# A change to a kernel

A Trainium2 kernel in Tile. Each change is traced through the code before it is run; then its result is given, and at the end why.

## The inputs

From the reference program:

~~~python
D_MODEL = 1024
BATCH = 1
SEQ = 512
DEPTH = 1
GRID_W = 64
CTX_LEN = 256
HG_HEADS = 4
HG_HEAD_DIM = 128
HG_WIDTH = HG_HEADS * HG_HEAD_DIM
DN_HEADS = 4
DN_HEAD_DIM = 128
DN_WIDTH = DN_HEADS * DN_HEAD_DIM
MIX_WIDTH = HG_WIDTH + DN_WIDTH
HG_CHUNK = 32
DN_CHUNK = 64
CONV_SIZE = 3
N_GROUPS = 4
EXPERTS_PER_GROUP = 4
N_EXPERTS = N_GROUPS * EXPERTS_PER_GROUP
TOP_K_IN_GROUP = 2
EXPERT_FF = 512
NORM_EPS = 1e-6
IN_SPLITS = [HG_WIDTH] * 5 + [DN_WIDTH] * 4 + [DN_HEADS] * 4
IN_COLS = sum(IN_SPLITS)
DEPTH_2 = 2
HEAD_DIM = 64
ROPE_THETA = 10000.0
Q_BLOCK = 128
EPS = 1e-6
N_MOD = 6
DIFF_HEADS = 4
DIFF_QK_DIM = HEAD_DIM
DIFF_V_DIM = 2 * HEAD_DIM
GQA_Q_HEADS = 8
GQA_KV_HEADS = 2
GQA_GROUP = GQA_Q_HEADS // GQA_KV_HEADS
ATTN_IN = DIFF_HEADS * (4 * DIFF_QK_DIM + DIFF_V_DIM) + (GQA_Q_HEADS + 2 * GQA_KV_HEADS) * HEAD_DIM
ATTN_OUT = DIFF_HEADS * DIFF_V_DIM + GQA_Q_HEADS * HEAD_DIM
SGU_DIM = D_MODEL
SGU_GROUPS = 4
SGU_CHUNK = 128
FFN_DIM = 2816
CONV_W = 3
def setup_inputs(seed=0):
    out = dict(first_inputs(seed))
    for name, value in second_inputs(seed + 1).items():
        if name != "x":
            out[name + "_2"] = value
    return out
def setup_inputs(seed=0):
    import zlib
    import numpy as np
    out = dict(_drawn_inputs(seed))
    spreads = {}
    factors = {'ctx': 3.984,
     'c_ctx': 6.634,
     'norm1_w': 7.722,
     'norm2_w': 6.238,
     'hg_norm_w': 8.0,
     'dn_norm_w': 8.0,
     'b_group': 8.0,
     'b_expert': 29.238,
     'final_norm_w': 2.741,
     'diff_lq1_2': 22.328,
     'diff_lq2_2': 3.477,
     'diff_lk2_2': 2.988,
     'diff_subln_2': 13.068,
     'gqa_q_norm_2': 8.0,
     'gqa_k_norm_2': 8.0,
     'sgu_b_s_2': 7.483,
     'ffn_conv_b_2': 19.026,
     'ffn_norm_2': 3.804,
     'diff_lk1_2': 8.0,
     'sgu_v_norm_2': 6.918}
    for name, (base, spread) in spreads.items():
        noise = np.random.default_rng([zlib.crc32(name.encode()), seed]).standard_normal(out[name].shape)
        drawn = base * np.exp(spread * noise) if base else spread * noise
        out[name] = jnp.asarray(drawn.astype(out[name].dtype))
    for name, factor in factors.items():
        out[name] = (out[name] * factor).astype(out[name].dtype)
    return out
~~~

## The kernel

This version passes the check below. Parts that the changes do not touch are left out, as marked.

~~~python
import math
from contextlib import ExitStack, contextmanager
from itertools import chain
import numpy as np
import concourse.bass as bass
import concourse.tile as tile
from concourse.bass import ds
from concourse import mybir
F32 = mybir.dt.float32
F32R = mybir.dt.float32r
BF16 = mybir.dt.bfloat16
I32 = mybir.dt.int32
# ... lines 13 to 16 left out
AX = mybir.AxisListType
PSUM = bass.MemoryType.PSUM
P = 128
D = 1024
KD = 8
T = 512
TC = 256
EPS = 1e-6
FFN = 2816
def const_arrays():
    cst = {}
    cst["ident"] = np.eye(P, dtype=np.float32)
    i = np.arange(P)
    cst["lt"] = (i[:, None] < i[None, :]).astype(np.float32)
    cst["le"] = (i[:, None] <= i[None, :]).astype(np.float32)
    cst["gt"] = (i[:, None] > i[None, :]).astype(np.float32)
    cst["ge"] = (i[:, None] >= i[None, :]).astype(np.float32)
    cst["neg0"] = np.where(i[None, :] > i[:, None], np.float32(-1e30), np.float32(0))
    cst["neg1"] = np.where(i[None, :] < i[:, None], np.float32(-1e30), np.float32(0))
    cst["prio"] = np.tile(np.array([4, 3, 2, 1], np.float32), (P, 1))
    cst["part"] = i[:, None].astype(np.float32)
    cst["tok"] = (i[:, None] + np.arange(4)[None, :] * P - T).astype(np.float32)
    cst["cand"] = np.tile(np.arange(64, dtype=np.float32) + 1, (P, 1))
    cst["iota"] = np.tile(i.astype(np.float32), (P, 1))
    names, cols, off = {}, [], 0
    for k, v in cst.items():
        v = v.reshape(P, -1)
        names[k] = (off, v.shape[1])
        cols.append(v)
        off += v.shape[1]
    return names, np.ascontiguousarray(np.concatenate(cols, axis=1), dtype=np.float32)
CST_NAMES, CST = const_arrays()
def rope_tables():
    inv = (np.float32(10000.0) ** (-np.arange(16, dtype=np.float32) / np.float32(16))).astype(np.float32)
    tok = np.arange(T)
    ang = np.concatenate([(tok // 64)[:, None].astype(np.float32) * inv,
                          (tok % 64)[:, None].astype(np.float32) * inv], axis=1).astype(np.float32)
    cos, sin = np.cos(ang), np.sin(ang)
    toks = lambda a: a.reshape(4, P, -1).transpose(1, 0, 2)
    return np.concatenate([toks(a).reshape(P, -1) for a in (np.repeat(cos, 2, axis=1), sin, -sin)], axis=1)
ROPE = np.ascontiguousarray(rope_tables(), dtype=np.float32)
def mixer_masks():
    u = np.arange(P)[:, None]
    t = np.arange(P)[None, :]
    ha = np.zeros((P, 2, 8, P), np.float32)
    sm = np.zeros((P, 2, 8, P), np.float32)
    for l in range(7):
        b = 64 >> l
        mid = t // (2 * b) * (2 * b) + b
        ha[:, 0, l] = np.where(t >= mid, (u >= mid) & (u <= t), (u > t) & (u < mid))
        ha[:, 1, l] = np.where(t < mid, (u >= t) & (u < mid), (u >= mid) & (u < t))
        same = u // (2 * b) == t // (2 * b)
        sm[:, 0, l] = same & (u < mid) & (t >= mid)
        sm[:, 1, l] = same & (u >= mid) & (t < mid)
    ha[:, 0, 7] = u <= t
    ha[:, 1, 7] = u >= t
    sm[:, :, 7] = np.eye(P, dtype=np.float32)[:, None, :]
    return ha.reshape(P, -1), sm
HA, SM = mixer_masks()
SB = np.ascontiguousarray(SM.sum(axis=1)[:, :7].reshape(P, -1))
SM = np.ascontiguousarray(SM[:, :, 2:7].reshape(P, -1))
VEC_ROWS = [
    ("c", 8), ("c_ctx", 8), ("c_2", 8), ("c_ctx_2", 8), ("norm1_w", 8), ("norm2_w", 8),
    ("final_norm_w", 8), ("mix_norm_2", 16), ("ffn_norm_2", 16), ("final_norm_2", 8),
    ("b_mod", 48), ("ada_b_2", 96), ("dn_conv_w", 108), ("ffn_conv_b_2", 88), ("ffn_conv_w_2", 264), ("sgu_b_s_2", 4),
]
VEC_OFF = {}
_o = 0
for _n, _r in VEC_ROWS:
    VEC_OFF[_n] = _o
    _o += _r
VEC_COLS = _o
def vec_layout(inputs):
    return np.concatenate([np.asarray(inputs[n]).reshape(-1, P) for n, _ in VEC_ROWS]).T
def feature_major(a):
    return np.asarray(a)[0].T.reshape(KD, P, -1).transpose(1, 0, 2)
def router_layout(inputs):
    w = np.zeros((P, KD, 32), np.float32)
    for n, o in (("w_group", 0), ("w_expert", 4)):
        a = np.asarray(inputs[n])[0].reshape(KD, P, -1).transpose(1, 0, 2)
# ... lines 97 to 106 stand in the diff
                active.append(part)
        turn += 1
        for part in list(active[::-1] if newest else active):
            if next(part, active) is active:
                active.remove(part)
        next(fill or iter(()), None)
    for _ in fill or ():
        pass
def side_by_side(*parts):
    parts = list(parts)
    while parts:
        parts = [p for p in parts if next(p, p) is not p]
        yield
def half_speed(steps):
    for _ in steps:
        yield
        yield
def weight_units():
    cols = lambda n, width=256: [((c, width),) for c in range(0, n, width)]
    rows8 = lambda cs: [(0, KD, c) for c in cs]
    wide = lambda starts: [(k, 4, ((c, 512),)) for c in starts for k in (0, 4)]
    out = [(k, 4, ((0, 256),)) for k in (0, 4)] + rows8(cols(D)[1:])
    mod = [(k, 4, c) for c in cols(6 * D, 512) for k in (0, 4)]
    up = []
    for f0 in (0, 11):
        for f in range(f0, f0 + 10, 2):
            up += [((f * P, 256),), ((FFN + f * P, 256),)]
        f = f0 + 10
        up.append(((f * P, P), (FFN + f * P, P)))
    heads = [((1536 + P * i, P), (2048 + P * i, P)) for i in range(4)]
    return {"w_mod": mod, "ada_w_2": mod, "w_out": out, "attn_w_out_2": out, "sgu_w_out_2": out,
            "w_in": rows8(cols(1024) + cols(4096)[10:] + heads + [((4624 - P, P),)]) + wide(range(1024, 2560, 512)) + wide([4096]),
            "attn_w_in_2": rows8(cols(2304)[8:]) + wide(range(0, 2048, 512)),
            "sgu_w_in_2": rows8(cols(1536)[4:]) + wide([0, 512, 1536]),
            "w_gate": [(k, 4, ((0, 512),)) for k in (0, 4)], "w_up": [(k, 4, ((0, 512),)) for k in (0, 4)],
            "w_down": [(k, 2, ((0, D),)) for k in (0, 2)], "ffn_w_up_2": rows8(up),
            "ffn_w_down_2": [(f + k, n, c) for f in (0, 11) for c in cols(D) for k, n in ((0, 8), (8, 3))]}
UNITS, UNIT_AT = weight_units(), {}
for _n, _us in UNITS.items():
    _o = 0
    for _k0, _nk, _cs in _us:
        UNIT_AT[_n, _k0, _nk, _cs] = _o
        _o += P * _nk * sum(c[1] for c in _cs)
def unit_layout(name, a):
    a = np.asarray(a)
    a = a.reshape(-1, *a.shape[-2:])
    out = []
    for k0, nk, cs in UNITS[name]:
        u = np.concatenate([a[:, k0 * P:(k0 + nk) * P, c:c + n] for c, n in cs], axis=2)
        out.append(u.reshape(len(a), nk, P, -1).transpose(0, 2, 1, 3).reshape(len(a), -1))
    return np.concatenate(out, axis=1)
class Weights:
    def __init__(self, aps, name, i=0, k=0):
        self.aps, self.name, self.i, self.k = aps, name, i, k
    def rows(self, k):
        return Weights(self.aps, self.name, self.i, self.k + k)
    def at(self, k0, nk, cols):
        o = UNIT_AT[self.name, self.k + k0, nk, tuple(cols)]
        s = slice(o, o + P * nk * sum(c[1] for c in cols))
        a = self.aps[self.name]
        if isinstance(self.i, int):
            return a[self.i, s].rearrange("(p c) -> p c", p=P)
        return a[ds(self.i, 1), s].rearrange("e (p c) -> (e p) c", p=P)
NG = 4
class Kern:
    def __init__(self, ctx, tc, aps):
        self.tc, self.nc, self.aps = tc, tc.nc, aps
        pool = lambda name, bufs, **k: ctx.enter_context(tc.tile_pool(name=name, bufs=bufs, **k))
        self.cp = pool("cp", 1)
        self.wp = pool("wp", 2)
        self.sp = pool("sp", 2)
        self.ps = pool("ps", 3, space=PSUM)
        self.scope = self.side = None
        self.nunit = self.npiece = 0
        self.rawx = self.rawo = None
        self.early = []
        self.split_on = [(None, None)]
    @contextmanager
    def phase(self, mm=0, split=4, raw=None):
        outer = self.scope, self.rawx
# ... lines 187 to 201 left out
    def pool(self, name, bufs=1, **k):
        return self.scope.enter_context(self.tc.tile_pool(name=name, bufs=bufs, side=self.side, **k))
    def split(self, hi, lo, src, hi_eng=None, lo_eng=None):
        nc = self.nc
        if hi_eng is None:
            nc.scalar.copy(hi, src)
# ... lines 208 to 210 left out
    def consts(self):
        nc = self.nc
        cst = self.cp.tile([P, CST.shape[1]], F32, name="cst")
        self.ident = cst[:, 0:P]
# ... lines 215 to 248 left out
    def silu_cols(self, name, name2):
# ... lines 250 to 252 left out
        for j, nme in enumerate((name, name2)):
# ... lines 254 to 256 left out
    def matvec_steps(self, cc, w, bias, out, chunks, pool=None, bufs=2, mm=False):
        nc = self.nc
        todo = iter([(ch, half) for ch in chunks for half in range(2)])
# ... lines 260 to 263 left out
            raw = (pool or self.wp).tile([P, 2048], F32, name="wraw", bufs=bufs).rearrange("p (k c) -> p k c", c=512)
            self.loaded = nc.sync.dma_start(raw.rearrange("p k c -> p (k c)"), w.at(half * 4, 4, [(ch * 512, 512)]))
            return raw
        raws = [load() for _ in range(bufs)]
        yield
        for ch in chunks:
# ... lines 270 to 279 left out
            nc.scalar.copy(ev, pt)
            yield
            tr = bank([P, 4, P])
            for s in range(4):
                nc.tensor.transpose(tr[:, s, :], ev[:, s * P:s * P + P], self.ident)
# ... lines 285 to 287 left out
            nc.vector.tensor_add(out[:, ch * 4:ch * 4 + 4, :], red,
                                 bias[:, ch * 4:ch * 4 + 4].unsqueeze(2).to_broadcast([P, 4, 2]))
            yield
    def matvec_on_dve(self, pool, cc, w, bias, out, chunks, nk=2, bufs=3):
        nc = self.nc
        for ch in chunks:
# ... lines 294 to 305 left out
            for s in range(4):
                nc.tensor.transpose(p[:, s, :], acc[:, s * P:s * P + P], self.ident)
# ... lines 308 to 329 left out
    def msq(self, accs, j0, nt, eps=EPS):
# ... lines 331 to 333 left out
        for i, a in enumerate(accs):
# ... lines 335 to 343 left out
    def spread(self, r):
        nt = r.shape[1]
        b = self.ps.tile([P, nt, P], F32, name="aux", tag="aux")
        for j in range(nt):
            self.nc.tensor.transpose(b[:, j, :], r[:, j:j + 1].to_broadcast([P, P]), self.ident)
# ... lines 349 to 369 left out
    def norm_mod(self, h, src, bs, w, mod, jsh, jsc, r):
# ... lines 371 to 374 left out
        with self.phase():
            tp = self.pool("nm", 4)
            for i, b in enumerate(bs):
# ... lines 378 to 386 left out
    def scale_by(self, x, bs, w):
        for i, b in enumerate(bs):
# ... lines 389 to 401 left out
                self.wp.tile([P, 2048], F32, name="wraw", bufs=2)
# ... lines 403 to 427 left out
    def gemm_feat(self, w, k0, nk, cols, h, t, halves=False):
        hhi, hlo = h
        ncb = sum(c[1] for c in cols) // P
        ps = [self.mmp.tile([P, t], F32, name="mm") for _ in range(ncb)]
# ... lines 432 to 440 left out
    def out_proj(self, w, ahis, alos, x, gate, last=True, lead=None):
        nk_all = len(ahis)
        acc, bs = None, []
        for oc in range(4):
            p = [self.mmp.tile([P, T], F32, name="mm") for _ in range(2)]
            pieces = lead if lead and oc == 0 else \
                ((k0 + kp, m, whi, wlo) for k0 in range(0, nk_all, 8)
                 for kp, m, whi, wlo in self.unit(w, k0, min(8, nk_all - k0), [(oc * 256, 256)]))
            halves = (slice(0, 256), slice(256, 512)) if last and oc == 3 else (slice(0, T),)
            if len(halves) > 1:
                pieces = list(pieces)
            for ts in halves:
# ... lines 453 to 458 left out
                for cb in range(2):
                    ob = oc * 2 + cb
                    self.residual(x, gate, ob, p[cb][:, ts], ts)
                    if last:
# ... lines 463 to 512 left out
    def to_feature(self, blocks, nt, h, w, done=()):
        nc = self.nc
        his, los, lead = [], [], []
        hhi, hlo = h
        for b, src in enumerate(blocks):
            if b % 4 == 0:
                lead += [(b + kp, m, whi, wlo) for kp, m, whi, wlo in self.unit(w.rows(b), 0, 4, [(0, 256)])]
            p = src
            if b not in done:
                p = self.ps.tile([P, nt, P], F32, name="aux", tag="aux")
                for j in range(nt):
                    nc.tensor.transpose(p[:, j, :], src[:, j, :], self.ident)
# ... lines 525 to 529 left out
        return his, los, lead
    def proj_feat(self, w, c0, ncb, hs):
        for h, t, evac in hs:
            for cb, p in enumerate(self.gemm_feat(w, 0, KD, [(c0, ncb * P)], h, t)):
# ... lines 534 to 537 left out
    def forget_into(self, pool, p, k, lf=None, hi=None, lo=None):
        nc = self.nc
        f = pool.tile([P, 2, 256], F32, name="lff", bufs=2)
        nc.scalar.copy(f, p)
# ... lines 542 to 551 left out
    def hg_first(self, cp, hc, h, w, t, s0):
        nc = self.nc
        v = cp.tile([P, 2, 512], F32, name="cv")
        for d in range(2):
# ... lines 556 to 571 left out
            for half in range(2 - 2 * d):
                def ev(dst):
                    def f(j, ps):
                        nc.scalar.copy(dst[:, j:j + 2, half * 256:half * 256 + 256], ps)
# ... lines 576 to 585 left out
    def hg_gates(self, pool, h, w, t, ox):
# ... lines 587 to 592 left out
        self.tok_into(ox, h, w, 1024, AF.Silu)
        yield
        self.gate_weight(pool, ox, "hg_norm_w")
    def hg_prep(self, pool, h, w, t, heads):
        nc = self.nc
        self.exp_ln()
        for hd in range(4):
# ... lines 600 to 603 left out
            yield from self.proj_tok_steps(w, [(1536 + P * hd, P), (2048 + P * hd, P)], h, 4, lambda j, ps:
                                           self.forget_into(pool, ps, at(kd, j), None, at(hl[0], j), at(hl[1], j)))
            for d in range(2):
                p = self.ps.tile([P, 4, P], F32, name="aux", tag="aux")
                for c in range(4):
                    nc.tensor.transpose(p[:, c, :], kd[:, c, d, :], self.ident)
                nc.scalar.copy(kq[:, 2 * d, :], p.rearrange("p a b -> p (a b)"))
# ... lines 611 to 630 left out
    def gate_weight(self, pool, g, name):
        nc = self.nc
        w = pool.tile([P, P], F32, name="hosq")
        nc.gpsimd.dma_start(w, self.aps[name][0:1, :].partition_broadcast(P))
        for j in range(4):
            gj = g[:, j, :].rearrange("p (h e) -> p h e", e=P)
            nc.gpsimd.tensor_mul(gj, gj, w.unsqueeze(1).to_broadcast([P, 4, P]))
# ... lines 638 to 647 left out
    def hg_core(self, ready, s0, ox, fill=None):
# ... lines 649 to 658 left out
        def head(h):
            if h not in heads:
# ... lines 661 to 664 left out
                for c in range(4):
                    nc.scalar.mul(v["att"][:, c, :], self.ident, v["dg"][:, c:c + 1])
            return heads[h]
        def finish(h):
            v = head(h)
            sq = cp.tile([P, 4, 2, P], F32, name="hss", bufs=1)
            for i in range(4):
                for d in range(2):
                    s, c = s0[:, d, h, :], i if d == 0 else 3 - i
                    nc.scalar.copy(sq[:, c, d, :], s)
# ... lines 675 to 679 left out
            po = self.ps.tile([P, 4, P], F32, name="aux", tag="aux")
            for c in range(4):
                nc.tensor.matmul(po[:, c, :], v["att"][:, c, :], v["v"][:, c, :], start=True, stop=False)
                for d in range(2):
                    nc.tensor.matmul(po[:, c, :], v["ec"][d][:, c * P:c * P + P], sq[:, c, d, :], start=False, stop=d == 1)
            self.head_out(cp, po, ox[:, :, h * P:h * P + P])
        def unit(h, pair, l0):
# ... lines 687 to 690 left out
            for d in range(2):
# ... lines 692 to 705 left out
                if l0 == 6:
                    nc.vector.tensor_copy(v["g"][d][:, pair * 2:pair * 2 + 2].unsqueeze(2),
# ... lines 708 to 718 left out
            for l in ls:
                nc.vector.copy_predicated(v["att"][:, pair * 2:pair * 2 + 2, :],
                                          sb[:, l, :].unsqueeze(1).to_broadcast([P, 2, P]), psm[:, l - l0])
            if pair and l0 == 6:
                yield from finish(h)
        in_turn((unit(h, pair, l0) for h in range(4) for pair in range(2) for l0 in (0, 2, 4, 6)), 4, 1, fill)
    def dn_ab(self, pool, ab, nt):
# ... lines 726 to 735 left out
        nc.vector.tensor_add(x, ab[:, :, 8:16], rows[:, 1, :].unsqueeze(1).to_broadcast(sh))
# ... lines 737 to 742 left out
        nc.vector.scalar_tensor_tensor(la, t, -1.0, rows[:, 0, :].unsqueeze(1).to_broadcast(sh),
# ... lines 744 to 747 left out
        for i, m in enumerate((self.c["le"], self.c["ge"], self.c["gt"], self.c["lt"], self.ones)):
# ... lines 749 to 761 left out
    def proj_ab(self, pool, w, h, t):
# ... lines 763 to 766 left out
        def ev(cb, p):
            nc.scalar.copy(tmp, p)
        self.proj_feat(w, 4624 - P, 1, [(h, t, ev)])
        p = self.ps.tile([P, nt, P], F32, name="aux", tag="aux")
        for j in range(nt):
            nc.tensor.transpose(p[:, j, :], tmp[:, j * P:j * P + P], self.ident)
        nc.vector.tensor_copy(ab, p[:, :, P - 16:])
        return ab
    def conv_tok(self, pool, dst, y, blk, nt, norm, scale=1.0):
# ... lines 776 to 778 left out
        for j in range(nt):
            nc.tensor.transpose(p[:, j, :], y[:, j * P:j * P + P], self.ident)
        if not norm:
            nc.scalar.copy(dst, p)
# ... lines 783 to 790 left out
        nc.vector.tensor_mul(dst, p, ss.unsqueeze(2).to_broadcast([P, nt, P]))
# ... lines 792 to 821 left out
    def back_feature(self, dst, src, nt):
        nc = self.nc
        for h in range(4):
            p = self.ps.tile([P, nt, P], F32, name="aux", tag="aux")
            for j in range(nt):
                nc.tensor.transpose(p[:, j, :], src[:, j, h * P:h * P + P], self.ident)
            nc.scalar.copy(dst[:, h, :], p.rearrange("p a b -> p (a b)"))
    DN_BUFS = {"r": 3, "e": 4, "a": 4, "at": 4, "ti": 4, "xi": 4, "y": 4, "xf": 3, "tb": 3, "res": 3, "qk": 2,
               "kd": 2, "vb": 2, "vn": 2, "oc": 1, "kkc": 4, "qkc": 4}
    def dn_chunk(self, pool, d, c, x, ab, s, po, finish=None, zero=False, last=False):
        nc = self.nc
        inc, exc = self.incs[d], self.c["lt" if d else "gt"]
        d4 = slice(4 * d, 4 * d + 4)
        full, hb = [P, 4, P], lambda ap: ap.unsqueeze(2).to_broadcast([P, 4, P])
        flat = lambda t: t.rearrange("p h s -> p (h s)")
        v4 = lambda t: t[:, c, :].rearrange("p (h e) -> p h e", e=P)
        cs = slice(c * P, c * P + P)
        tile_ = lambda n, dt=F32: pool.tile(full, dt, name="dn" + n, bufs=self.DN_BUFS[n])
        aux = lambda: self.ps.tile(full, F32, name="aux", tag="aux")
        mmt = lambda: self.mmp.tile(full, F32, name="mm")
        def mm4(p, l, r, start=True, stop=True):
            for h in range(4):
                nc.tensor.matmul(p[:, h, :], l[:, h, :], r[:, h, :], start=start, stop=stop)
        def tr4(p, src):
            for h in range(4):
                nc.tensor.transpose(p[:, h, :], src[:, h, :], self.ident)
        def set_blocks(dst, d, l, p, n):
            b = 64 >> l
            for o in range(0, P, 2 * b):
                rows, cols = slice(o + d * b, o + d * b + b), slice(o + b - d * b, o + 2 * b - d * b)
                (nc.scalar.copy if n else nc.vector.tensor_copy)(dst[rows, :, cols], p[rows, :, cols])
        eng = nc.vector if po is None else nc.gpsimd
        p = aux()
        for i, l in enumerate(("lah", "lal")):
            r = tile_("r", F32R)
            eng.tensor_mul(r, exc.unsqueeze(1).to_broadcast(full), hb(ab[l].bitcast(F32)[:, c, d4]))
            nc.tensor.matmul(flat(p), inc, flat(r), start=i == 0, stop=False)
        nc.tensor.matmul(p, self.identb, self.neg[:, d, :].unsqueeze(1).to_broadcast(full), start=False, stop=True)
        e = tile_("e")
        nc.scalar.activation(e, p, AF.Exp)
        a = tile_("a")
        eng.tensor_mul(a, exc.unsqueeze(1).to_broadcast(full), hb(ab["nbeta"][:, c, d4]))
        yield
        if ("kk", c) not in x:
            for n, l in (("kk", "kT"), ("qk", "qT")):
                if l in x:
                    p = mmt()
                    mm4(p, x[l][:, :, cs], x["kT"][:, :, cs])
                    dst = pool.tile(full, F32, name=f"dn{n}c", bufs=self.DN_BUFS[n + "c"])
                    x[n, c] = [dst] * 2
                    nc.scalar.copy(dst, p)
        nc.vector.tensor_mul(a, a, e)
        nc.vector.tensor_mul(a, a, x["kk", c][0])
        yield
        p = aux()
        tr4(p, a)
        at = tile_("at", F16)
        id16 = self.ident16.unsqueeze(1).to_broadcast(full)
        mt = lambda l: self.smask[:, 1 - d, l - 2, :].unsqueeze(1).to_broadcast(full)
        mx = lambda l: self.smask[:, d, l - 2, :].unsqueeze(1).to_broadcast(full)
        ti, xi = tile_("ti", F16), tile_("xi", F16)
        with self.tc.issue_after(nc.scalar.copy(at, p).ins):
            nc.scalar.copy(xi, id16)
        nc.scalar.copy(ti, id16)
        nc.vector.copy_predicated(xi, mx(6), at)
        nc.vector.copy_predicated(ti, mt(6), a)
        after_a = nc.gpsimd.tensor_sub(a, a, self.ident.unsqueeze(1).to_broadcast(full))
        for l in range(5, -1, -1):
            yield
            p = aux()
            mm4(p, at, ti)
            y = tile_("y", F16)
            nc.scalar.copy(y, p)
            pz = mmt()
            mm4(pz, y, xi)
            pt = mmt()
            mm4(pt, xi, y)
            if l == 0:
                xf, tb = tile_("xf"), tile_("tb", BF16)
                nc.scalar.copy(xf, xi)
                nc.scalar.copy(tb, ti)
                ti, xi = tb, xf
            if l < 2:
                set_blocks(xi, d, l, pz, 0)
                set_blocks(ti, 1 - d, l, pt, 1)
            else:
                nc.vector.copy_predicated(xi, mx(l), pz)
                nc.vector.copy_predicated(ti, mt(l), pt)
        for i in range(2):
            yield
            p = mmt()
            nc.tensor.matmul(p, self.identb, self.identb.unsqueeze(1).to_broadcast(full), start=True, stop=False)
            for h in range(4):
                nc.tensor.matmul(p[:, h, :], a[:, h, :], xf[:, h, :], start=False, stop=h == 3)
            res = tile_("res", BF16)
            nc.scalar.copy(res, p)
            p = mmt()
            mm4(p, tb, res)
            nc.vector.tensor_add(xf, xf, p)
        yield
        if po is not None:
            nc.gpsimd.tensor_mul(e, e, x["qk", c][d])
            p = aux()
            tr4(p, e)
            qk = tile_("qk")
            nc.scalar.copy(qk, p)
        kd, vb = tile_("kd"), tile_("vb")
        with self.tc.issue_after(after_a.ins):
            nc.gpsimd.tensor_mul(vb, v4(x["v"]), hb(ab["beta"][:, c, d4]))
            if not last:
                self.after = nc.gpsimd.tensor_mul(kd, v4(x["k"]), hb(ab["kd"][:, c, d4])).ins
        yield
        if not zero:
            p = mmt()
            mm4(p, x["kT"][:, :, cs], s)
            for h in range(4):
                nc.vector.scalar_tensor_tensor(vb[:, h, :], p[:, h, :], ab["nkb"][:, c, 4 * d + h:4 * d + h + 1],
                                               vb[:, h, :], op0=ALU.mult, op1=ALU.add)
            yield
        p = mmt()
        mm4(p, xf, vb)
        vn = tile_("vn")
        nc.scalar.copy(vn, p)
        yield
        if po is not None:
            p = mmt()
            mm4(p, x["qT"][:, :, cs], s)
            p2 = mmt()
            mm4(p2, qk, vn)
            o = tile_("oc")
            for h in range(4):
# ... lines 953 to 959 stand in the diff
        p = mmt()
        mm4(p, kd, vn)
        if zero:
            nc.scalar.copy(s, p)
            return
        for h in range(4):
            nc.vector.scalar_tensor_tensor(s[:, h, :], s[:, h, :], ab["gt"][:, c, 4 * d + h:4 * d + h + 1], p[:, h, :],
                                           op0=ALU.mult, op1=ALU.add)
    def dn_consts(self, pool):
        nc = self.nc
        self.identb = pool.tile([P, P], BF16, name="identb")
        nc.vector.tensor_copy(self.identb, self.ident)
        self.ident16 = pool.tile([P, P], F16, name="ident16")
        nc.vector.tensor_copy(self.ident16, self.ident)
        self.neg = pool.tile([P, 2, P], BF16, name="neg")
        for d in range(2):
            nc.vector.tensor_copy(self.neg[:, d, :], self.c[f"neg{d}"])
        self.incs = [pool.tile([P, P], F32R, name="m" + k) for k in ("le", "ge")]
        for m, k in zip(self.incs, ("le", "ge")):
            nc.vector.tensor_copy(m, self.c[k])
        self.smask = pool.tile([P, 2, 5, P], U8, name="smask")
        nc.gpsimd.dma_start(self.smask.rearrange("p d l t -> p (d l t)"), self.aps["sm"])
    def dn_ctx(self, ap, tp, hc, w, spilled):
        nc = self.nc
        x = {n: tp.tile([P, 2, 512], F32, name="c" + n) for n in ("k", "v")}
        x["kT"] = tp.tile([P, 4, TC], F32, name="ckT")
        self.dnrows = rows = ap.tile([P, 2, 8], F32, name="dnr")
        for i, n in enumerate(("dn_a_log", "dn_dt_bias")):
            nc.gpsimd.dma_start(rows[:, i, :], self.aps[n].rearrange("o d h -> o (d h)").partition_broadcast(P))
        self.exp_ln()
        nc.scalar.activation(rows[:, 0, :], rows[:, 0, :], AF.Exp)
        self.cab = self.dn_ab(ap, self.proj_ab(tp, w, hc, TC), 2)
        yield
        for i, n in ((1, "k"), (2, "v")):
            yield from self.dn_conv(tp, w, hc, TC, i, x[n], False)
        self.back_feature(x["kT"], x["k"], 2)
        for n in x:
            nc.sync.dma_start(spilled[n], x[n])
    def dn_proj(self, st, h, w, ox, spilled):
        nc = self.nc
        xc = {n: st.tile(list(spilled[n].shape), F32, name="dnc_" + n) for n in ("k", "v", "kT")}
        x = {n: st.tile([P, 4, 512], F32, name="dn_" + n) for n in ("k", "v", "qT", "kT")}
        with self.phase():
            tp = self.pool("dnt", 1)
            ab = self.dn_ab(st, self.proj_ab(tp, w, h, T), 4)
            x["q"] = tp.tile([P, 4, 512], F32, name="dn_q")
            for i, n in ((1, "k"), (0, "q"), (2, "v")):
                for _ in self.dn_conv(tp, w, h, T, i, x[n], True):
                    self.split_on = [(None, nc.gpsimd)]
                if i < 2:
                    self.back_feature(x[n + "T"], x[n], 4)
            for n in xc:
                nc.sync.dma_start(xc[n], spilled[n])
            self.tok_into(ox, h, w, 4096, AF.Silu)
        return xc, x, ab
    def dn_core(self, op, xc, x, ab, s0, ox, fill=None):
        nc = self.nc
        cp = self.pool("dnk", 1)
        o = op.tile([P, 4, 4, P], F32, name="dno")
        def finish(c):
# ... lines 1020 to 1028 stand in the diff
                c = i if d == 0 else 3 - i
# ... lines 1030 to 1036 stand in the diff
        nc.vector.tensor_reduce(m, v, axis=AX.X, op=ALU.max)
        r = pool.tile([P, 4, n], F32, name=name + "r")
        nc.vector.tensor_tensor(r, v, m.unsqueeze(2).to_broadcast([P, 4, n]), op=ALU.is_equal)
        nc.vector.tensor_mul(r, r, self.c["prio"].unsqueeze(1).to_broadcast([P, 4, n]))
        rm = pool.tile([P, 4], F32, name=name + "rm")
        nc.vector.tensor_reduce(rm, r, axis=AX.X, op=ALU.max)
        o = pool.tile([P, 4, n], F32, name=name + "o")
        nc.vector.tensor_tensor(o, r, rm.unsqueeze(2).to_broadcast([P, 4, n]), op=ALU.is_equal)
        return m, o
    def slot_onehot(self, pool, posm, name, bufs=2):
        nc = self.nc
        n = posm.shape[2]
        oh = pool.tile([P, 4, n, P], F32R, name=name + "oh", bufs=bufs)
        for e in range(n):
            nc.vector.tensor_tensor(oh[:, :, e, :], self.c["iota"].unsqueeze(1).to_broadcast([P, 4, P]),
                                    posm[:, :, e:e + 1].to_broadcast([P, 4, P]), op=ALU.is_equal)
        return oh
    def gather_slots(self, pool, hd, row, bufs=2):
        xt = pool.tile([P, D], F32, name="xt", bufs=bufs)
        self.nc.gpsimd.indirect_dma_start(out=xt, out_offset=None, in_=hd,
                                          in_offset=bass.IndirectOffsetOnAxis(ap=row, axis=0))
        return xt
    def slots_feature(self, pool, xt, bufs=2):
        nc = self.nc
        hi, lo = (pool.tile([P, KD, P], F32R, name="xg" + n, bufs=bufs) for n in ("hi", "lo"))
        for k0 in (0, 4):
            p = self.ps.tile([P, 4, P], F32, name="aux", tag="aux")
            for k in range(4):
                nc.tensor.transpose(p[:, k, :], xt[:, (k0 + k) * P:(k0 + k + 1) * P], self.ident)
            self.split(hi[:, k0:k0 + 4, :], lo[:, k0:k0 + 4, :], p)
        return hi, lo
    def hidden(self, pool, x, wg, wu, bufs=2):
        nc = self.nc
        pp = []
        for w in (wg, wu):
            p = self.mmp.tile([P, 512], F32, name="mm")
            for k0 in (0, 4):
                for kp, m, whi, wlo in self.unit(w, k0, 4, [(0, 512)]):
                    for k in range(m):
                        kk = k0 + kp + k
                        self.mm3(p, x[0][:, kk, :], x[1][:, kk, :], whi[:, k, :], wlo[:, k, :], kk == 0, kk == 7)
                if kk < 7:
                    yield
            pp.append(p)
        sg = pool.tile([P, 512], F32, name="esg", bufs=1)
        nc.scalar.activation(sg, pp[0], AF.Silu)
        a = pool.tile([P, 512], F32, name="ea", bufs=bufs)
        nc.vector.tensor_mul(a, sg, pp[1])
        yield a
    def turned(self, pool, a, bufs=2):
        nc = self.nc
        p = self.ps.tile([P, 4, P], F32, name="aux", tag="aux")
        for k in range(4):
            nc.tensor.transpose(p[:, k, :], a[:, k * P:k * P + P], self.ident)
        hi = pool.tile([P, 4, P], F32R, name="eahi", bufs=bufs)
        lo = pool.tile([P, 4, P], F32R, name="ealo", bufs=bufs)
        self.split(hi, lo, p)
        return hi, lo
    def down(self, pool, a, wd, ysd, slot, bufs=2):
        nc = self.nc
        ahi, alo = a
        py = [self.mmp.tile([P, 512], F32, name="mm") for _ in range(2)]
        for k0 in (0, 2):
            for kp, m, whi, wlo in self.unit(wd, k0, 2, [(0, D)]):
                k, kk = 0, k0 + kp
                for c in range(2):
                    cs = slice(c * 512, c * 512 + 512)
                    self.mm3(py[c], ahi[:, kk, :], alo[:, kk, :], whi[:, k, cs], wlo[:, k, cs], kk == 0, kk == 3)
        y = pool.tile([P, D], F32, name="ey", bufs=bufs)
        nc.scalar.mul(y[:, 0:512], py[0], slot[1])
        nc.scalar.mul(y[:, 512:], py[1], slot[1])
        nc.gpsimd.indirect_dma_start(out=ysd, out_offset=bass.IndirectOffsetOnAxis(ap=slot[0], axis=0), in_=y,
                                     in_offset=None, compute_op=ALU.add)
    def slot_rows(self, pool, oh, tw, name):
        nc = self.nc
        n = oh.shape[2]
        p = self.ps.tile([P, n * P], F32, name="aux", tag="aux")
        for j in range(4):
            nc.tensor.matmul(p[:3 * n, :], tw[:, j].rearrange("p e c -> p (e c)"), oh[:, j].rearrange("p n s -> p (n s)"),
                             start=j == 0, stop=j == 3)
# ... lines 1117 to 1119 left out
        for i in range(n):
            nc.tensor.transpose(p[:, i, :], s[:3 * n, i * P:i * P + P], self.ident[:3 * n, :3 * n])
# ... lines 1122 to 1131 left out
    def moe(self, dp, late, ysd, hd, x, bs, mod, fill):
# ... lines 1133 to 1136 left out
        fill = fill(mvstack.enter_context(tc.tile_pool(name="mv", bufs=1)))
        next(fill)
        lg = rp.tile([P, 4, 32], F32, name="lg")
        ht = rp.tile([P, 4, D], F32, name="ht")
        with self.phase():
# ... lines 1142 to 1145 left out
            for i, b in enumerate(bs):
                j0, ts = 2 * i, slice(i * 256, i * 256 + 256)
                for k in range(KD):
# ... lines 1149 to 1156 left out
                    for j in range(2):
                        nc.tensor.transpose(p[:, j, k % 2, :], h[:, j * P:j * P + P], self.ident)
                    if k % 2:
                        nc.scalar.copy(ht[:, j0:j0 + 2, (k - 1) * P:(k + 1) * P], p.rearrange("p j k e -> p j (k e)"))
# ... lines 1161 to 1163 left out
            nc.scalar.copy(ev, plg)
            p = self.ps.tile([P, 4, P], F32, name="aux", tag="aux")
            for j in range(4):
                nc.tensor.transpose(p[:, j, :], ev[:, j * P:j * P + P], self.ident)
            nc.vector.tensor_reduce(lg, p.rearrange("p j (g c) -> p j c g", c=32), axis=AX.X, op=ALU.add)
            nc.vector.tensor_add(lg[:, :, 0:20], lg[:, :, 0:20], self.br.unsqueeze(1).to_broadcast([P, 4, 20]))
        for _ in fill:
# ... lines 1171 to 1177 left out
        nc.vector.tensor_sub(ge, gl, gm.unsqueeze(2).to_broadcast(s4))
# ... lines 1179 to 1183 left out
        nc.vector.tensor_mul(t44, el, goh.unsqueeze(3).to_broadcast(s44))
# ... lines 1185 to 1197 left out
        for c, o in enumerate((o1, o2)):
            nc.vector.tensor_mul(e12[:, c].rearrange("p j (g e) -> p j g e", e=4),
                                 goh.unsqueeze(3).to_broadcast(s44), o.unsqueeze(2).to_broadcast(s44))
# ... lines 1201 to 1213 left out
        nc.vector.tensor_copy(tw[:, :, :, 0], self.c["tok"].unsqueeze(2).to_broadcast([P, 4, 16]))
        ew = rp.tile([P, 2, 4, 16], F32, name="ew")
        nc.vector.tensor_mul(ew, e12, wt.unsqueeze(3).to_broadcast([P, 2, 4, 16]))
# ... lines 1217 to 1239 left out
        with self.phase():
# ... lines 1241 to 1257 left out
            *_, a = steps
            for e in range(16):
# ... lines 1260 to 1271 left out
                if e < 15:
                    *_, a = steps
# ... lines 1274 to 1276 left out
    def moe_add(self, pool, sums, ysd, x, gate, w):
# ... lines 1278 to 1285 left out
        for k in range(KD):
            p = self.ps.tile([P, 4, P], F32, name="aux", tag="aux")
            for j in range(4):
                nc.tensor.transpose(p[:, j, :], ys[:, j, k * P:k * P + P], self.ident)
# ... lines 1290 to 1294 left out
    def moe_overflow(self, dp, hd, ysd, tw, posm, ovl):
        nc, tc = self.nc, self.tc
        why = "counted on the chip from one-hot choices"
        nov = nc.values_load(ovl[0:1, 0:1], min_val=0, max_val=8, skip_runtime_bounds_check_because=why)
        pd = dp.tile([64, P, 16], F32, name="pd")
        with tc.If(nov > 0), self.phase():
# ... lines 1301 to 1308 left out
            with tc.For_i(0, nov) as i, self.phase():
# ... lines 1310 to 1317 left out
                oh = self.slot_onehot(lp, pm[:, 0:4].bitcast(F32).unsqueeze(2), "o", 1)
# ... lines 1319 to 1321 left out
                *_, a = self.hidden(lp, x, w("w_gate"), w("w_up"), 1)
                self.down(lp, self.turned(lp, a, 1), w("w_down"), ysd, rows[0], 1)
            self.early, self.rawo = early, None
    def rope(self, pool, x, nh, t0):
# ... lines 1326 to 1329 left out
        for j in range(4):
# ... lines 1331 to 1333 left out
            nc.gpsimd.tensor_mul(t[:, :, :, 0], xj[:, :, :, 1], nsin[:, j].unsqueeze(1).to_broadcast(sh))
            nc.gpsimd.tensor_mul(t[:, :, :, 1], xj[:, :, :, 0], sin[:, j].unsqueeze(1).to_broadcast(sh))
            nc.vector.tensor_mul(x[:, j], x[:, j], cos[:, j].unsqueeze(1).to_broadcast([P, nh, 64]))
            nc.vector.tensor_add(x[:, j], x[:, j], t.rearrange("p h e two -> p h (e two)"))
    def head_rms(self, pool, x, nt, nh, w):
        nc = self.nc
        for j in range(nt):
# ... lines 1341 to 1345 left out
            nc.vector.tensor_mul(x[:, j], x[:, j], ss.unsqueeze(2).to_broadcast([P, nh, 64]))
            nc.vector.tensor_mul(x[:, j], x[:, j], w.unsqueeze(1).to_broadcast([P, nh, 64]))
    def stack(self, pool, src, nt, both, name, bufs=4):
        nc = self.nc
        st = pool.tile([P, nt, 3, 64], F32R, name=f"st{nt}", bufs=2)
        nc.scalar.copy(st[:, :, 0, :], src)
# ... lines 1352 to 1355 left out
        for b in range(1 + both):
            o = pool.tile([P, nt * P], F32R, name=f"{name}{b}", bufs=bufs)
            for j0 in range(0, nt, 4):
# ... lines 1359 to 1362 left out
                (nc.vector.tensor_copy if b else nc.scalar.copy)(o[:, j0 * P:(j0 + n) * P],
# ... lines 1364 to 1381 left out
    def transpose_p(self, pool, p):
        nc = self.nc
        pt = pool.tile([P, 6, P], F32, name="pT", bufs=4)
        for a, n in ((0, 3), (3, 3)):
            tp = self.ps.tile([P, n, P], F32, name="aux", tag="aux")
            for j in range(n):
                nc.tensor.transpose(tp[:, j, :], p[:, (a + j) * P:(a + j + 1) * P], self.ident)
            (nc.vector.tensor_copy if a else nc.scalar.copy)(pt[:, a:a + n, :], tp)
        return pt
    def attention_proj(self, kp, qp, hcs):
# ... lines 1392 to 1406 left out
        def run(c0, dst, halves=False):
            nt = dst.shape[1]
            def ev(j, ps):
                nc.scalar.copy(dst[:, j:j + 2], ps)
            self.proj_tok(w, c0, 256, [(hcs[nt == 4], nt, ev)], halves)
        def wide(c0, dsts, scale=1.0):
            nt, n = dsts[0].shape[1], 512 // len(dsts)
            def ev(j, ps):
                for i, dst in enumerate(dsts):
# ... lines 1416 to 1418 left out
                    else:
                        nc.scalar.copy(dst[:, j], p)
# ... lines 1421 to 1440 left out
    def attention_core(self, t):
# ... lines 1442 to 1444 left out
        nc.vector.tensor_copy(self.identr, self.ident)
# ... lines 1446 to 1448 left out
        for i, n in enumerate(("diff_lq1_2", "diff_lk1_2", "diff_lq2_2", "diff_lk2_2")):
# ... lines 1450 to 1477 left out
        def unit(n, qt):
# ... lines 1479 to 1484 left out
            ps = [self.softmax_exp(cp, self.scores(q, k, qt), sm[:, qt, j:j + 1]) for j, (q, k) in enumerate(hd["qk"])]
# ... lines 1486 to 1507 left out
            for k in range(6):
                for j, pt in enumerate(pts):
# ... lines 1510 to 1513 left out
        in_turn((unit(n, qt) for n in range(8) for qt in range(4)), 3, 1, None, True)
    def gqa_out(self, pool, o, av, sm):
# ... lines 1516 to 1518 left out
        for j in range(4):
            for i in range(2):
                nc.tensor.matmul(p[i * 64:i * 64 + 64, j, :], sm[:, j, i:i + 1].to_broadcast([P, 64]), self.ident,
                                 start=True, stop=True, tile_position=(0, i * 64))
        nc.scalar.copy(o, p)
        nc.vector.tensor_mul(o, o, av)
    def diff_out(self, pool, o, i, av, sm, sub):
# ... lines 1526 to 1530 left out
        nc.vector.tensor_mul(od, av, r.to_broadcast([P, 4, P]))
# ... lines 1532 to 1543 left out
    def sgu(self, x, h, hz, gate):
# ... lines 1545 to 1553 left out
        for g in range(4):
            nc.tensor.transpose(p[:, g, :], ws[:, g, :], self.ident)
# ... lines 1556 to 1585 left out
        his, los, lead = self.to_feature([z[:, :, i * P:i * P + P] for i in range(KD)], nt, hz, w)
        return self.out_proj(w, his, los, x, gate, lead=lead)
    def conv_ffn(self, l, x, h, gate, fill=iter(())):
# ... lines 1589 to 1593 left out
        for half in range(2):
# ... lines 1595 to 1598 left out
            while f < f0 + nblk:
# ... lines 1600 to 1603 left out
                for ui, cols in enumerate(units):
# ... lines 1605 to 1632 left out
                for _ in range(1 + (f < 8)):
                    next(fill, None)
# ... lines 1635 to 1644 left out
    def final_out(self, x, bs, w, out):
        nc = self.nc
        for i, b in enumerate(bs):
# ... lines 1648 to 1650 left out
            for k, n in ((0, 2), (2, 2), (4, 2), (6, 2)):
                xk = x[:, k:k + n, ts]
                with ExitStack() as after:
                    if i == 0 and k >= 4:
                        after.enter_context(self.tc.issue_after(self.added.ins))
                    nc.vector.tensor_mul(xk, xk, b.unsqueeze(1).to_broadcast([P, n, 256]))
                nc.sync.dma_start(out[:, k:k + n, ts], xk)
def build(tc, aps):
    nc = tc.nc
    with ExitStack() as ctx:
# ... lines 1661 to 1668 left out
        ada0 = lambda f, chunks, *a: f(cc2, K.weights("ada_w_2"), K.vec("ada_b_2", 0, 48), mod0, chunks, *a)
# ... lines 1670 to 1677 left out
        with K.phase():
            mp = K.pool("mix")
            oxh = mp.tile([P, 4, 512], F32, name="oxh")
            with ExitStack() as hstack:
                h = K.new_h(hstack.enter_context(tc.tile_pool(name="h", bufs=1, side="right")))
                with K.phase():
# ... lines 1684 to 1686 left out
                    with K.phase(4, 3):
                        hc = K.new_h(K.pool("hpc"), TC)
                        K.side = "right"
                        with K.phase():
                            xp = K.pool("xp")
                            with K.phase():
# ... lines 1693 to 1697 left out
                                for _ in range(4):
# ... lines 1699 to 1701 left out
                                for _ in wm:
                                    pass
                            K.norm_mod(hc, xc, [K.spread(r)], n1, mod, 0, 1, 1)
                        with K.phase():
# ... lines 1706 to 1709 left out
                            with tc.issue_after(K.loaded.ins):
# ... lines 1711 to 1713 left out
                            with tc.issue_after(K.loaded.ins):
# ... lines 1715 to 1718 left out
                            for _ in first:
                                next(wm, None)
                            for _ in wm:
                                pass
                        K.split_on = [(None, None), (None, nc.gpsimd)]
                        with K.phase():
# ... lines 1725 to 1727 left out
                            for _ in K.dn_ctx(mp, tp, hc, w, dnd):
                                next(lat, None)
                                next(wm, None)
                            for _ in chain(lat, wm):
# ... lines 1732 to 1756 left out
            with K.phase(4):
                h = K.new_h(K.pool("hp"))
                his, los, lead = K.to_feature([o[:, :, i * P:i * P + P] for o in (oxh, oxd) for i in range(4)], 4, h,
# ... lines 1760 to 1769 left out
                bs = K.out_proj(K.weights("w_out"), his, los, x, mod[:, 16:24, :], lead=lead)
# ... lines 1771 to 1802 left out
        with K.phase(4):
            hp = K.pool("hp")
            with K.phase():
                his, los, lead = K.to_feature([t[n][:, :, i * P:i * P + P] for n in ("qa", "qb") for i in range(4)], 4,
                                              K.new_h(K.pool("ho")), K.weights("attn_w_out_2"), range(4, 8))
                bs = K.out_proj(K.weights("attn_w_out_2"), his, los, x, mod0[:, 16:24, :], lead=lead)
                qstack.close()
            for l, mod in enumerate((mod0, mod1)):
# ... lines 1811 to 1815 left out
                with K.phase():
                    mv = K.pool("mv")
                    fill = chain(*(K.matvec_on_dve(mv, cc2, K.weights("ada_w_2", i), K.vec("ada_b_2", 48 * i, 48 * i + 48), m, chs, 2, 4)
                                   for i, m, chs in ((0, mod0, range(10, 12)), (1, mod1, range(12)))))
                    K.split_on = [(None, None), (None, None if l else nc.gpsimd)]
                    bs = K.conv_ffn(l, x, h, mod[:, 40:48, :], iter(()) if l else fill)
                    K.split_on = [(None, None)]
            K.final_out(x, bs, K.vec("final_norm_2"), aps["out"])
_INS = ["w_mod", "w_in", "w_out", "hg_norm_w", "dn_a_log", "dn_dt_bias", "dn_norm_w", "w_gate", "w_up", "w_down", "ada_w_2", "attn_w_in_2", "attn_w_out_2", "diff_lq1_2",
# ... lines 1825 to 1833 left out
def kernel(**inputs):
    import concourse.bacc as bacc
    from concourse.bass_utils import run_bass_kernel_spmd
# ... lines 1837 to 1846 left out
~~~

## The check

Each version is built for the chip and then run in the instruction-level simulator with its race detector on. The run must end, and the outputs must be finite and agree with the reference within bounds. A version can fail by a data race, a semaphore race, a deadlock, NaN or inf, wrong values, a read of memory that it has not written, or a refusal by the build. The simulator fills memory that was never written with NaN and refuses most reads of bytes that still belong to an earlier tile. Tile gives a tile its slot at its first write; tiles of one tag take their slots in the order in which the code first writes them, while other ready work may be reordered; a deadlock over slots is found when the kernel is built.

## Change 1, to the kernel above

~~~diff
--- before.py
+++ after.py
@@ -97,10 +97,10 @@
         w[:, :, o:o + a.shape[2]] = a
     b = np.concatenate([np.asarray(inputs[n]).reshape(1, -1) for n in ("b_group", "b_expert")], axis=1)
     return w.reshape(P, -1), b
-def in_turn(parts, most, every, fill=None, newest=False):
+def in_turn(parts, most, every, fill=None, newest=False, lead=0):
     parts, active, turn, more = iter(parts), [], 0, True
     while active or more:
-        if more and len(active) < most and turn % every == 0 or not active:
+        if more and len(active) < most and (turn % every == 0 or turn < lead) or not active:
             part = next(parts, None)
             more = part is not None
             if more:
@@ -953,7 +953,7 @@
                 nc.scalar.mul(o[:, h, :], p[:, h, :], ab["ec"][:, c, 4 * d + h:4 * d + h + 1])
             nc.vector.tensor_add(o if finish else po, o, p2)
             if finish:
-                nc.gpsimd.tensor_add(po, po, o)
+                (nc.vector if last else nc.gpsimd).tensor_add(po, po, o)
                 finish()
         if last:
             return
@@ -1020,9 +1020,10 @@
             self.head_out(op, o[:, c], ox[:, c, :].rearrange("p (h e) -> p h e", e=P))
         self.exp_ln()
         def first(chunk):
-            with self.tc.issue_after(self.after):
-                self.gate_weight(op, ox, "dn_norm_w")
-            yield from chunk
+            for i, _ in enumerate(chunk):
+                if i == 9:
+                    self.gate_weight(op, ox, "dn_norm_w")
+                yield
         chunks = [self.dn_chunk(cp, d, i if d == 0 else 1 - i, xc, self.cab, s0[:, d], None, None, i == 0) for i in range(2) for d in range(2)]
         for i in range(4):
             for d in range(2):
@@ -1030,7 +1031,7 @@
                 chunks.append(self.dn_chunk(cp, d, c, x, ab, s0[:, d], o[:, c], None if i < 2 else
                                             lambda c=c: finish(c), False, i == 3))
         chunks[NG] = first(chunks[NG])
-        in_turn(iter(chunks), 5, 3, fill)
+        in_turn(iter(chunks), 5, 3, fill, lead=4)
     def first_max(self, pool, v, n, name):
         nc = self.nc
         m = pool.tile([P, 4], F32, name=name + "m")
~~~

### Trace

1. The diff, hunk by hunk.
- `in_turn`: gains `lead=0`; admission becomes `(turn % every == 0 or turn < lead)`. It touches only the order in which code is traced.
- `dn_chunk`: the final `tensor_add(po, po, o)` moves from GpSimd to VectorE when `last`. It touches `o[:, c]` ([P,4,P] F32) and the one-slot tile `dnoc`.
- `first`: `gate_weight` moves from before chunk 4 to just after its tenth segment, and loses its `issue_after(self.after)` edge. It touches `ox` and the tile `hosq`.
- `dn_core`: `in_turn(iter(chunks), 5, 3, fill, lead=4)`. Through trace order it touches every `dn…` tag and the PSUM tags `aux` and `mm`.

2. The segments of `dn_chunk`, cut at its yields.
- seg0: `r`, `e`, `a`.
- seg1: `kk`/`qk` and the two multiplies into `a`.
- seg2: `tr4(p, a)` into `aux`, then `at`, `ti`, `xi`.
- seg3 to seg8: the loop l = 5 to 0, each with one `aux`, one `y` and two `mm` tiles.
- seg9 and seg10: the two refinement trips, each reading `a[:, h, :]` into an `mm` tile.
- seg11: `qk`, `kd`, `vb`.
- Non-zero chunks: seg12 reads `s`, seg13 makes `vn`, seg14 updates `s`.
- Zero chunks skip the read of `s`, so `vn` is seg12 and `nc.scalar.copy(s, p)` is seg13.

3. Admissions under the new rule. Turns 0, 1, 2, 3 admit chunks 0, 1, 2, 3. At turn 6, `6 % 3 == 0` and four are active, so 4 < 5 admits chunk 4. At turns 9 and 12 five are active. Chunk 0 ends at turn 13, chunk 1 at 14, and chunk 5 enters at turn 15. Before the change the first five starts were 0, 3, 6, 9, 12. `hg_core` and the attention call keep `lead=0`, and `turn < 0` is never true there.

4. Is the recurrent state still read after it is written in code? Chunk 0 writes `s0[:, 0]` at turn 13; chunk 2 reads it at turn 2 + 12 = 14. Chunk 1 writes at 14 and chunk 3 reads at 15. Chunk 2 updates at 16 and chunk 4 reads at 18. Chunk 3 updates at 17 and chunk 5 reads at 27. Later chunks start at 18, 21, 24, 27, 30, 33; the last, chunk 11, reads at 45, after chunk 9's update at 41. State order survives, by one turn at the tightest.

5. Are shared `("kk", c)` tiles present when read? Chunk 1 makes context c = 1 at turn 2 and chunk 2 uses it at turn 3. Chunk 0 makes c = 0 at turn 1 and chunk 3 uses it at turn 4. The fifth `kkc` tile comes from chunk 6 at turn 19, long after those reads. This closes.

6. Is the VectorE add legal and ordered? `po` and `o` are both SBUF F32 tiles of full partition range starting at partition 0, and VectorE already adds `o` and `p2`. The first writers of `o[:, 3]` and `o[:, 0]` are chunks 5 and 4, which finish at turns 29 and 20, before chunks 10 and 11 reach seg14 at 44 and 47. Tile tracks the dependency through the tile accesses. It closes.

7. Is `ox` weighted before `finish` uses it? `enumerate` reaches i = 9 after chunk 4's seg9, at turn 15. The first `finish` is chunk 8's, at turn 38. The wrapper yields once per inner yield and ends when the inner generator ends, so it drops no segment. Dropping the `issue_after` edge removes an ordering hint; the data order on `ox` is still given by its accesses. It closes.

8. Do the slot counts still match the tighter starts? Chunk 4's `r` follows reads confined to seg0 of earlier chunks. `e` has 4 slots; chunk 4 wants the slot of chunk 0, whose `e` is last read in seg1 at turn 1, because `po is None`. That closes.

9. `a` also has 4 slots. Chunk 4 first writes its `a` in seg0 at turn 6: `eng.tensor_mul(a, exc..., hb(ab["nbeta"]...))`. All four slots belong to chunks 0 to 3. Each is last read by `nc.tensor.matmul(p[:, h, :], a[:, h, :], xf[:, h, :], ...)` in seg10: turns 10, 11, 12, 13. So the write must wait for chunk 0's seg10, which the code writes four turns later. Formerly chunk 4 wrote `a` at turn 12, after turn 10.

10. Waiting for a later instruction is not yet a deadlock, since other ready work may go ahead. The question is whether chunk 0 can reach seg10 while chunk 4's `a` is unwritten. Chunk 4 in code order: seg1 at turn 7 makes `kk` and `qk` through `mm` without `a`, so those proceed; its multiplies into `a` wait. At turn 8 seg2 does `p = aux()` and `tr4(p, a)`. That is the first write of this `aux` tile, and it waits for `a`.

11. What follows that `aux` tile in the tag's order? In turn 8 chunks 0 to 3 come earlier in `active`, so their `aux` tiles precede it, and chunk 0's seg8 can complete. Turn 9 then runs:
- Chunk 0 seg9: two `mm` tiles, which can proceed.
- Chunk 1 seg8: `p = aux()`, `mm4(p, at, ti)`. It is the next `aux` tile after chunk 4's, so its first write must follow that blocked write.
- Chunk 1's `y` is copied from that `p`; its `pz` and `pt`, both `mm` tiles, need `y`. They wait.

Turn 10: chunk 0 seg10 takes `p = mmt()`. In the `mm` tag this tile comes after chunk 1's `pz` and `pt` of turn 9, so its first write waits for them.

12. The chain closes on itself. Chunk 4's `a` needs chunk 0's `a` released; that needs chunk 0's seg10 matmul; its `mm` tile must follow chunk 1's `pz`; `pz` needs chunk 1's `y`, hence its `aux` tile; that must follow chunk 4's seg2 `aux` tile; and that one reads chunk 4's `a`.

Could another slot of `a` free earlier? Chunks 1 to 3 reach seg10 still later. Could a larger PSUM pool break the ring? No: the `aux` and `mm` links come from first-write order within a tag, not from the number of slots. `fill` may add tiles to these tags, but it removes none of the links.

13. The same spacing also presses on `at`, `ti` and `xi` (4 slots each, chunk 0 holding them to turn 8, chunk 4 wanting them at turn 8 after it in the list), which is in order. `xf` has 3 slots, taken in seg8: chunk 3 wants one at turn 11, while chunk 0's is last read in seg12 at turn 12. That is a second tight place, not needed for the finding.

14. Weighing: state order, the VectorE add and the moved weighting all close. The ring in step 12 depends on no timing; it follows from four `a` slots, a fifth chunk at turn 6 and first-write order. The forecast is a slot deadlock found while the kernel is built, before any value is computed.

Verdict before the run: it deadlocks (chance of passing: 7 in 100).

### Result

The version deadlocked.

~~~text
DeadlockException: Deadlock detected!
Tile dna_4899 (needed by I-4900, InstTensorTensor from kernel.py::863) is waiting for a slot of tag 'dna' (without tag= or offset=, a tile's tag is its name) of pool 'dnk' (bufs=4); all of that tag's slots are held by dna_4518, dna_4543, dna_4593, dna_4648.
Tile dnvb_5501 (needed by I-5502, InstTensorTensor from kernel.py::930) is waiting for a slot of tag 'dnvb' (without tag= or offset=, a tile's tag is its name) of pool 'dnk' (bufs=2); all of that tag's slots are held by dnvb_5333, dnvb_5429.
Tile dnkd_5500 (needed by I-5503, InstTensorTensor from kernel.py::932) is waiting for a slot of tag 'dnkd' (without tag= or offset=, a tile's tag is its name) of pool 'dnk' (bufs=2); all of that tag's slots are held by dnkd_5332, dnkd_5428.
Tile dnr_5799 (needed by I-5800, InstTensorTensor from kernel.py::857) is waiting for a slot of tag 'dnr' (without tag= or offset=, a tile's tag is its name) of pool 'dnk' (bufs=3); all of that tag's slots are held by dnr_5641, dnr_5644, dnr_5796.
Tile wraw_5223 (needed by I-5224, InstDMACopy from kernel.py::265) is waiting for a slot of tag 'wraw' (without tag= or offset=, a tile's tag is its name) of pool 'wp' (bufs=2); all of that tag's slots are held by wraw_5008, wraw_5014.
Tile dnti_5748 (needed by I-5752, InstTensorCopy from kernel.py::885) is waiting for a slot of tag 'dnti' (without tag= or offset=, a tile's tag is its name) of pool 'dnk' (bufs=4); all of that tag's slots are held by dnti_4628, dnti_4709, dnti_4790, dnti_5106.
If the tiles on a line above must be live at the same time, raise bufs= for their tag or give some of them another tag.
  line 1844, in kernel: with tile.TileContext(nc, schedule_with_timeline_sim=True) as tc:
~~~

## Trying a fix

Steps 9 to 12 found this: dna_4899, needed by I-4900 at line 863, is chunk 4's `a`; dna_4518, dna_4543, dna_4593 and dna_4648 are those of chunks 0 to 3. The repair must start chunk 4 after turn 10; gating admission needs no added space.

~~~diff
--- before.py
+++ after.py
@@ -101,5 +101,5 @@
     parts, active, turn, more = iter(parts), [], 0, True
     while active or more:
-        if more and len(active) < most and (turn % every == 0 or turn < lead) or not active:
+        if more and len(active) < most and (turn < lead or turn % every == 0 and turn >= lead * every) or not active:
             part = next(parts, None)
             more = part is not None
~~~

Chunks 0 to 3 still start at turns 0 to 3; chunk 4 starts at 12, after chunk 0's seg10 at 10, and later chunks keep the starts they had before the change. No tile is added. The remaining risk is `xf`: chunk 3 writes at 11, chunk 0 last reads at 12, holding one `mm` slot meanwhile; with a few `mm` slots that clears. `kd` is in order at 13 and 14. Passing is likely. Chance of passing: 83 in 100.

The patched version passed the check.

The run confirms that the gate breaks the ring: the build and check pass, though the patched version was not run on a chip. The patch cures the fault and keeps the four close starts, giving up chunk 4's start at turn 6. "The repair must start chunk 4 after turn 10" is too strong: chunk 0 precedes chunk 4 within a turn, so turn 10 would do for `a`, and a fifth slot for `a` would also break this ring, at the cost of space; neither was run. The try's "a few `mm` slots" guessed at a size that stands in left-out lines.

## Why change 1 failed

The deciding rule is the check's: tiles of one tag are first written in code order, so other ready work cannot carry a later tile past a blocked one. The slot count stands in `DN_BUFS`. Before the change, starts at 0, 3, 6, 9 and 12 protected the lines: the fifth claim on `a` followed chunk 0's last read at turn 10 in the code.

On a chip. The build stops while the instructions are being ordered, so no program exists and nothing reaches a chip.

The trace in hindsight. The forecast was right; steps 9 to 12 decided it, and they hold.

Step 11's "the next `aux` tile" takes no account of what `fill` may place between turns; step 12 covers that, since an added tile removes no link.

Step 13's second tight place is real as counted: chunk 3 wants `xf` at turn 11, and chunk 0 last reads its own at turn 12. The patched version keeps both turns and passes, so that place alone makes no deadlock there. With chunk 4 starting at turn 6 it was not tested apart from the ring.

Step 4's reads by chunk 4 move from turn 18 to turn 24 in the patched version, which widens the distance from chunk 2's update at 16.

To carry over. When a change makes interleaved generators start closer together, recompute for each tag the turn of the claim that exceeds `bufs` against the turn of the last read that frees a slot. If the claim is traced first, follow the first-write order of every shared tag, in SBUF or PSUM, to see whether that read can still be reached.
